# Order of the per-tile Pool work in phase A: layer-norm statistics, head-norm statistics and modulation row stores

A Trainium2 kernel in raw Bass, reviewed for correctness before it was run.

## The reference

~~~python
import jax, jax.numpy as jnp
from jax import lax
import numpy as np
D_MODEL = 1024
BATCH = 1
SEQ = 1024
DEPTH = 1
GRID_W = 64
CTX_LEN = 256
HEAD_DIM = 64
N_Q_HEADS = 12
N_KV_HEADS = 4
Q_PER_KV = N_Q_HEADS // N_KV_HEADS
ATTN_WIDTH = N_Q_HEADS * HEAD_DIM
KV_WIDTH = N_KV_HEADS * HEAD_DIM
N_FOURIER_GROUPS = 4
FOURIER_GROUP_DIM = 64
FOURIER_WIDTH = N_FOURIER_GROUPS * FOURIER_GROUP_DIM
MIX_WIDTH = FOURIER_WIDTH + ATTN_WIDTH
IN_WIDTH = FOURIER_WIDTH + ATTN_WIDTH + 2 * KV_WIDTH
Q_BLOCK = 128
ROPE_BASE = 10000.0
N_EXPERTS = 16
EC_CAPACITY_FACTOR = 2
D_EXPERT = 2048
N_MOD = 6
NORM_EPS = 1e-6
kernel_name = "hymba_fnet_gqa_ec_moe_dit"
def rms_norm(x, g):
    xf = x.astype(jnp.float32)
    y = xf * lax.rsqrt(jnp.mean(xf * xf, axis=-1, keepdims=True) + NORM_EPS)
    return (y * g.astype(jnp.float32)).astype(x.dtype)
def modulate(x, g, shift, scale):
    return rms_norm(x, g) * (1 + scale) + shift
def split_projection(p):
    f = p[..., :FOURIER_WIDTH]
    q = p[..., FOURIER_WIDTH:FOURIER_WIDTH + ATTN_WIDTH]
    k = p[..., FOURIER_WIDTH + ATTN_WIDTH:FOURIER_WIDTH + ATTN_WIDTH + KV_WIDTH]
    v = p[..., FOURIER_WIDTH + ATTN_WIDTH + KV_WIDTH:]
    return f, q, k, v
def fourier_mix(f, w_four):
    B, N = f.shape[:2]
    fg = f.reshape(B, N, N_FOURIER_GROUPS, FOURIER_GROUP_DIM).astype(jnp.float32)
    y = jnp.fft.fftn(fg, axes=(1, 3), norm="ortho").real.astype(f.dtype)
    y = jnp.einsum('bngc,gcd->bngd', y, w_four)
    return y.reshape(B, N, FOURIER_WIDTH)
def rope_1d(x, pos):
    half = x.shape[-1] // 2
    freqs = ROPE_BASE ** (-jnp.arange(half, dtype=jnp.float32) / half)
    ang = pos.astype(jnp.float32)[:, None] * freqs[None, :]
    cos = jnp.cos(ang)[None, :, None, :]
    sin = jnp.sin(ang)[None, :, None, :]
    x1 = x[..., :half].astype(jnp.float32)
    x2 = x[..., half:].astype(jnp.float32)
    return jnp.concatenate([x1 * cos - x2 * sin, x1 * sin + x2 * cos], axis=-1).astype(x.dtype)
def axial_rope(x, row, col):
    h = HEAD_DIM // 2
    return jnp.concatenate([rope_1d(x[..., :h], row), rope_1d(x[..., h:], col)], axis=-1)
def heads(t, n_heads, g):
    B, N = t.shape[:2]
    return rms_norm(t.reshape(B, N, n_heads, HEAD_DIM), g)
def gqa_block(qi, k_all, v_all):
    s = jnp.einsum('bqkgd,bskd->bkgqs', qi, k_all).astype(jnp.float32) * (HEAD_DIM ** -0.5)
    p = jax.nn.softmax(s, axis=-1).astype(v_all.dtype)
    return jnp.einsum('bkgqs,bskd->bqkgd', p, v_all)
def latent_attention(q, k_lat, v_lat, k_ctx, v_ctx):
    B, N = q.shape[:2]
    k_all = jnp.concatenate([k_lat, k_ctx], axis=1)
    v_all = jnp.concatenate([v_lat, v_ctx], axis=1)
    nb = N // Q_BLOCK
    qb = q.reshape(B, nb, Q_BLOCK, N_KV_HEADS, Q_PER_KV, HEAD_DIM).swapaxes(0, 1)
    o = lax.map(lambda qi: gqa_block(qi, k_all, v_all), qb)
    return o.swapaxes(0, 1).reshape(B, N, ATTN_WIDTH)
def context_attention(q, k, v):
    B, L = q.shape[:2]
    qg = q.reshape(B, L, N_KV_HEADS, Q_PER_KV, HEAD_DIM)
    return gqa_block(qg, k, v).reshape(B, L, ATTN_WIDTH)
def expert_choice_ffn(h, w_router, w_gate, w_up, w_down):
    B, N, D = h.shape
    cap = EC_CAPACITY_FACTOR * N // N_EXPERTS
    aff = jax.nn.softmax(jnp.einsum('bnd,de->bne', h, w_router).astype(jnp.float32), axis=-1)
    gates, idx = lax.top_k(aff.swapaxes(1, 2), cap)
    bidx = jnp.arange(B)[:, None, None]
    xe = h[bidx, idx]
    hid = jax.nn.silu(jnp.einsum('becd,edf->becf', xe, w_gate)) * jnp.einsum('becd,edf->becf', xe, w_up)
    ye = jnp.einsum('becf,efd->becd', hid, w_down) * gates[..., None].astype(h.dtype)
    return jnp.zeros_like(h).at[bidx, idx].add(ye)
def setup_inputs(seed: int = 0) -> dict:
    key = jax.random.key(seed)
    ks = jax.random.split(key, 20)
    f32 = jnp.float32
    nrm = lambda k, shp, s: jax.random.normal(k, shp, f32) * s
    return {
        "x": nrm(ks[0], (BATCH, SEQ, D_MODEL), 1.0),
        "c": nrm(ks[1], (BATCH, D_MODEL), 1.0),
        "ctx": nrm(ks[2], (BATCH, CTX_LEN, D_MODEL), 1.0),
        "c_ctx": nrm(ks[3], (D_MODEL,), 1.0),
        "w_mod": nrm(ks[4], (DEPTH, D_MODEL, N_MOD * D_MODEL), 0.5 * D_MODEL ** -0.5),
        "b_mod": nrm(ks[5], (DEPTH, N_MOD * D_MODEL), 0.02),
        "norm_mix_g": 1.0 + nrm(ks[6], (DEPTH, D_MODEL), 0.1),
        "norm_ffn_g": 1.0 + nrm(ks[7], (DEPTH, D_MODEL), 0.1),
        "w_in": nrm(ks[8], (DEPTH, D_MODEL, IN_WIDTH), D_MODEL ** -0.5),
        "w_four": nrm(ks[9], (DEPTH, N_FOURIER_GROUPS, FOURIER_GROUP_DIM, FOURIER_GROUP_DIM), FOURIER_GROUP_DIM ** -0.5),
        "q_norm_g": 1.0 + nrm(ks[10], (DEPTH, HEAD_DIM), 0.1),
        "k_norm_g": 1.0 + nrm(ks[11], (DEPTH, HEAD_DIM), 0.1),
        "w_out": nrm(ks[12], (DEPTH, MIX_WIDTH, D_MODEL), MIX_WIDTH ** -0.5),
        "w_router": nrm(ks[13], (DEPTH, D_MODEL, N_EXPERTS), D_MODEL ** -0.5),
        "w_gate": nrm(ks[14], (DEPTH, N_EXPERTS, D_MODEL, D_EXPERT), D_MODEL ** -0.5),
        "w_up": nrm(ks[15], (DEPTH, N_EXPERTS, D_MODEL, D_EXPERT), D_MODEL ** -0.5),
        "w_down": nrm(ks[16], (DEPTH, N_EXPERTS, D_EXPERT, D_MODEL), D_EXPERT ** -0.5),
        "final_norm_g": 1.0 + nrm(ks[17], (D_MODEL,), 0.1),
    }
def reference(x, c, ctx, c_ctx, w_mod, b_mod, norm_mix_g, norm_ffn_g, w_in, w_four,
              q_norm_g, k_norm_g, w_out, w_router, w_gate, w_up, w_down, final_norm_g):
    B, N, _ = x.shape
    rows = N // GRID_W
    row = jnp.repeat(jnp.arange(rows, dtype=jnp.int32), GRID_W)
    col = jnp.tile(jnp.arange(GRID_W, dtype=jnp.int32), rows)
    for l in range(DEPTH):
        last = l == DEPTH - 1
        mod_x = (jax.nn.silu(c) @ w_mod[l] + b_mod[l])[:, None, :]
        mod_c = (jax.nn.silu(c_ctx) @ w_mod[l] + b_mod[l])[None, None, :]
        sh1, sc1, g1, sh2, sc2, g2 = jnp.split(mod_x, N_MOD, axis=-1)
        csh1, csc1, cg1, csh2, csc2, cg2 = jnp.split(mod_c, N_MOD, axis=-1)
        hx = modulate(x, norm_mix_g[l], sh1, sc1)
        hc = modulate(ctx, norm_mix_g[l], csh1, csc1)
        fx, qx, kx, vx = split_projection(hx @ w_in[l])
        fc, qc, kc, vc = split_projection(hc @ w_in[l])
        qx = axial_rope(heads(qx, N_Q_HEADS, q_norm_g[l]), row, col)
        kx = axial_rope(heads(kx, N_KV_HEADS, k_norm_g[l]), row, col)
        vx = vx.reshape(B, N, N_KV_HEADS, HEAD_DIM)
        kc = heads(kc, N_KV_HEADS, k_norm_g[l])
        vc = vc.reshape(B, ctx.shape[1], N_KV_HEADS, HEAD_DIM)
        attn_x = latent_attention(qx, kx, vx, kc, vc)
        four_x = fourier_mix(fx, w_four[l])
        x = x + g1 * (jnp.concatenate([four_x, attn_x], axis=-1) @ w_out[l])
        x = x + g2 * expert_choice_ffn(modulate(x, norm_ffn_g[l], sh2, sc2),
                                       w_router[l], w_gate[l], w_up[l], w_down[l])
        if not last:
            qc = heads(qc, N_Q_HEADS, q_norm_g[l])
            attn_c = context_attention(qc, kc, vc)
            four_c = fourier_mix(fc, w_four[l])
            ctx = ctx + cg1 * (jnp.concatenate([four_c, attn_c], axis=-1) @ w_out[l])
            ctx = ctx + cg2 * expert_choice_ffn(modulate(ctx, norm_ffn_g[l], csh2, csc2),
                                                w_router[l], w_gate[l], w_up[l], w_down[l])
    return rms_norm(x, final_norm_g)
_drawn_inputs = setup_inputs
def setup_inputs(seed=0):
    import zlib
    import numpy as np
    out = dict(_drawn_inputs(seed))
    spreads = {}
    factors = {'ctx': 8.0,
     'c_ctx': 3.504,
     'b_mod': 4.156,
     'norm_mix_g': 4.409,
     'norm_ffn_g': 3.05,
     'q_norm_g': 8.0,
     'k_norm_g': 8.0}
    for name, (base, spread) in spreads.items():
        noise = np.random.default_rng([zlib.crc32(name.encode()), seed]).standard_normal(out[name].shape)
        drawn = base * np.exp(spread * noise) if base else spread * noise
        out[name] = __import__('jax').numpy.asarray(drawn.astype(out[name].dtype))
    for name, factor in factors.items():
        out[name] = (out[name] * factor).astype(out[name].dtype)
    return out
~~~

## The kernel before

This version deadlocked:

~~~text
DeadlockException: Deadlock detected!
simulate(): machine quiescent with 17 timeline(s) still parked — deadlock:
  core 0 I-115: parked on SemWait { wait: SyncWait { sync_type: semaphore, id: 136, ant_name: Some("a_qlo_done"), wait_mode: sem_ge_imm, wait_value: Some(1), wait_reg: None }, receive_overhead_ns: 0 }
  core 0 I-1535: parked on SemWait { wait: SyncWait { sync_type: semaphore, id: 116, ant_name: Some("a_xn_done"), wait_mode: sem_ge_imm, wait_value: Some(4), wait_reg: None }, receive_overhead_ns: 12 }
  core 0 I-275: parked on SemWait { wait: SyncWait { sync_type: semaphore, id: 130, ant_name: Some("a_ss16_done"), wait_mode: sem_ge_imm, wait_value: Some(2), wait_reg: None }, receive_overhead_ns: 35 }
  core 0 I-277: parked on DeviceAcquire { device: Engine { engine: Pool, component: WAIT_STAGE }, role: OTHER, parts: DeviceParts { mask: 65535, mode: 0 } }
  core 0 I-279: parked on DeviceAcquire { device: Engine { engine: Pool, component: WAIT_STAGE }, role: OTHER, parts: DeviceParts { mask: 65535, mode: 0 } }
  core 0 I-281: parked on DeviceAcquire { device: Engine { engine: Pool, component: WAIT_STAGE }, role: OTHER, parts: DeviceParts { mask: 65535, mode: 0 } }
  core 0 I-283: parked on DeviceAcquire { device: Engine { engine: Pool, component: WAIT_STAGE }, role: OTHER, parts: DeviceParts { mask: 65535, mode: 0 } }
[cut]
~~~

Parts that the change does not touch are left out, as marked.

~~~python
from contextlib import ExitStack
import numpy as np
import concourse.bass as bass
from concourse import mybir
P = 128
D = 1024
N = 1024
L = 256
HD = 64
NQ, NKV = 12, 4
REP = NQ // NKV
FG, FD = 4, 64
FW = FG * FD
QW, KW = NQ * HD, NKV * HD
IN = FW + QW + 2 * KW
QK = QW + KW
NH = NQ + NKV
E = 16
DE = 2048
CAP = 2 * N // E
GRID = 64
EPS = 1e-6
ROOT = float(D) ** 0.5
KD = D // P
TL, TC = N // P, L // P
TS = TL + TC
KEYS = N + L
HALF = N // 2
UC = 512
UM = 256
SCALE = HD ** -0.5 * HD
# ... lines 32 to 34 left out
ALU = mybir.AluOpType
ACT = mybir.ActivationFunctionType
AX = mybir.AxisListType.X
INPUTS = ["x", "c", "ctx", "c_ctx", "b_mod", "norm_mix_g", "norm_ffn_g", "w_four",
          "q_norm_g", "k_norm_g", "w_out", "w_router", "final_norm_g"]
def constants():
    n, m = np.arange(N // 2)[:, None], np.arange(N // 2)[None, :]
    m = np.concatenate([m[:, 0::2], m[:, 1::2]], 1)
    turn = 2 * np.pi * ((n * m) % N) / N
    sines = np.sin(turn)
    sines[:, 0] = 1 - 2 * (n[:, 0] % 2)
    dft = np.stack([np.cos(turn), sines]).astype(np.float32)
    dft = dft.reshape(2, 2, TL // 4, P, N // 2).transpose(0, 1, 3, 2, 4)
    a = 2 * np.pi * np.outer(np.arange(FD), np.arange(FD)) / FD
    scale = 1 / np.sqrt(N * FD)
    two = np.eye(P // FD)
    chan = np.stack([np.kron(two, np.cos(a) * scale), np.kron(two, -np.sin(a) * scale),
                     np.kron(two, np.sin(a) * scale)]).astype(np.float32)
    half = HD // 4
    freqs = (10000.0 ** (-np.arange(half, dtype=np.float32) / np.float32(half))).astype(np.float32)
    pos = np.arange(N)
    ang = [np.float32(p)[:, None] * freqs[None] for p in (pos // GRID, pos % GRID)]
    cos = np.concatenate([f(x.astype(np.float32)) for x in ang for f in (np.cos, np.cos)], 1)
    sin = np.concatenate([s * np.sin(x.astype(np.float32)) for x in ang for s in (-1, 1)], 1)
    rope = np.stack([cos, sin]).astype(np.float32).reshape(2, TL, P, HD).transpose(2, 0, 1, 3).reshape(P, 2 * TL * HD)
    return {"dft": dft, "chan": chan, "rope": rope}
def column_units(w, n):
    return w.reshape(KD, P, w.shape[1] // n, n).transpose(2, 1, 0, 3).reshape(w.shape[1] // n, P, KD * n)
def expert_weights(w_gate, w_up, w_down):
    j = DE // UC
    g, u = (w.reshape(E, 2, KD // 2, P, j, UC).transpose(0, 4, 1, 3, 2, 5).reshape(E, j, 2, P, KD * UC // 2) for w in (w_gate, w_up))
    d = w_down.reshape(E, j, 2, UC // P // 2, P, D).transpose(0, 1, 2, 4, 3, 5).reshape(E, j, 2, P, UC // P // 2 * D)
    return np.stack([g, u, d], axis=2)
def build(nc, a, out):
    ctx = ExitStack()
    def dram(name, shape, dt):
        return nc.dram_tensor(name, shape, dt, kind="Internal").ap()
    def sem(name):
        return ctx.enter_context(nc.semaphore(name))
    def sb(name, shape, dt=F32, where=ctx):
        return where.enter_context(nc.sbuf_tensor(name, shape, dt))
    x_d = a["x"].rearrange("b (t p) d -> (b t) p d", p=P)
    ctx_d = a["ctx"].rearrange("b (t p) d -> (b t) p d", p=P)
    out_d = out.rearrange("b (t p) d -> (b t) p d", p=P)
    w_mod, w_in = a["w_mod"], a["w_in"]
    def row(v):
        return v.partition_broadcast(P)
    q_d = dram("q_scratch", [TL, NQ, HD, 2 * P], F32)
    mod_d = dram("mod_scratch", [4 * D], F32)
    h2_d = dram("h2_scratch", [N, D], F32)
    acc_d = dram("acc_scratch", [N, D], F32)
    with ctx:
        psum = ctx.enter_context(nc.psum_tensor("banks", [P, 8, 512], F32))
        ident = sb("ident", [P, P])
        ones = sb("ones", [P, P])
        G1, SH2, SC2, G2 = range(4)
        eps_c = sb("eps_c", [P, 2])
        K = ExitStack()
        ks = sb("ks", [P, NKV, KEYS], F32R, K)
        vs = sb("vs", [P, TS, NKV, 2, HD], F32R, K)
        f_tok = sb("f_tok", [P, TL, FW], F32, K)
        unit_in = nc_phase_a(nc, sem, a, psum, ident, ones, eps_c, ks, vs, f_tok, q_d, mod_d, x_d, ctx_d, w_mod, w_in)
        y_t = sb("y_t", [P, 2, N], F32, K)
        rows = ctx.enter_context(nc.sbuf_tensor("rows", [P, 4, D], F32, side="right"))
        aff = ctx.enter_context(nc.sbuf_tensor("aff", [E, N], F32, side="right"))
        nc_phase_b(nc, ctx, sem, sb, a, K, psum, ident, ones, rows, aff, eps_c, ks, vs, f_tok, y_t,
                   q_d, mod_d, h2_d, acc_d, x_d)
        K.close()
        nc_phase_m(nc, ctx, sem, sb, a, psum, ident, rows, aff, eps_c, h2_d, acc_d, out_d, unit_in)
def after(eng, sem_, v):
    if not (isinstance(v, int) and v <= 0):
        eng.wait_ge(sem_, v)
def nc_phase_a(nc, sem, a, psum, ident, ones, eps_c, ks, vs, f_tok, q_d, mod_d, x_d, ctx_d, w_mod, w_in):
    KB = 1024
    base = (nc.sbuf_base + 63) // 64 * 64
    def at(name, shape, dt, off):
        return nc.alloc_sbuf_tensor_at(name, shape, dt, offset=base + off)
    NCH = IN // UC
    CW = KD * UC
    HALF_UNIT = KD * UM // 2
    RING = 3
    w_hi = at("a_w_hi", [P, NCH, KD, UC], F32R, 0)
    w_raw = at("a_w_raw", [P, NCH, KD, UC], F32, 48 * KB)
    w_lo = at("a_w_lo", [P, NCH, KD, UC], F32R, 48 * KB)
    h_hi = [at(f"a_h_hi{i}", [P, KD, P], F32R, (96 + 4 * i) * KB) for i in range(2)]
    h_lo = [at(f"a_h_lo{i}", [P, KD, P], F32R, (104 + 4 * i) * KB) for i in range(2)]
    h_f = [at(f"a_h_f{i}", [P, KD, P], F32, (104 + 4 * i) * KB) for i in range(2)]
    prj = at("a_prj", [P, QK], F32, 112 * KB)
    qkn = at("a_qkn", [P, QK], F32, 116 * KB)
    ring = [at(f"a_ring{i}", [P, HALF_UNIT], F32, (120 + 4 * i) * KB) for i in range(RING)]
    xt = at("a_xt", [P, D], F32, 132 * KB)
    sq = at("a_sq", [P, QK], F32, 136 * KB)
    rope = at("a_rope", [P, 2, TL, HD], F32, 140 * KB)
    qst = at("a_qst", [P, 8, 2, P], F32R, 144 * KB)
    c_rows = at("a_c_rows", [2, 2 * D], F32, 144 * KB)
    acc = [at(f"a_acc{i}", [P, UM], F32, (152 + i) * KB) for i in range(2)]
    junk = at("a_junk", [P, D], mybir.dt.bfloat16, 154 * KB)
    small = 156 * KB
    g_qk = at("a_g_qk", [P, 2, HD], F32, small)
    vec = at("a_vec", [5 * KD, P], F32, small + 512)
    c_sig = at("a_c_sig", [P, KD, 2], F32, small + 1024)
    bg_col = at("a_bg_col", [P, 3 * KD], F32, small + 1088)
    mod_col = at("a_mod_col", [P, 2, 2, KD], F32, small + 1184)
    stat = at("a_stat", [P, 2, 4], F32, small + 1312)
    ss = at("a_ss", [P, 4, NH], F32, small + 1344)
    bm_col, g_col = bg_col[:, 0:2 * KD], bg_col[:, 2 * KD:3 * KD]
    slot_at = (16, 24, 0, 8, 96, 104, 112, 120)
    slot = [at(f"a_slot{i}", [P, KD, UM], F32, o * KB) for i, o in enumerate(slot_at)]
    s = {n: sem("a_" + n) for n in (
        "ident_done", "small_in", "kv_tab", "rope_in", "vec_t", "silu_done", "c_row_done", "c_col_done", "cols_done", "unit_used",
        "wh_done", "wl_done", "x_in", "ss_done", "mean_done", "rstd_done", "xn_done", "xT_done", "hf_done", "hh_done", "hl_done",
        "pj0", "pj1", "pj2", "ev0", "ev1", "ev2", "sq_done", "v_done", "g_done", "ss16_done", "eps_done", "rstd16_done", "rope_done",
        "qt_done", "qhi_done", "qlo_done", "q_out", "k_out", "mod_used", "row_mm", "row_ev", "row_out", "preset",
        "dve_order", "pool_order")}
    unit_in = [sem(f"a_unit_in{i}") for i in range(8)]
    w_raw_in = [sem(f"a_w_raw_in{i}") for i in range(NCH)]
    ring_in = [sem(f"a_ring_in{i}") for i in range(RING)]
    NC_UNITS, NR_UNITS = 2 * D // UM, 4 * D // UM
    XT, PJ, QT, MB = 0, 2, 5, 7
    def lat(n):
        return n >= TC
    def qt_count(n):
        return min(n, TC) + 2 * max(n - TC, 0)
    def w_parts(c):
        return 2 * (2, 1, 0).index(c)
    def units_of(n):
        return (2 * (n - TC), 2 * (n - TC) + 1) if lat(n) else ()
    with nc.Block() as block:
        @block.sync
        def _(sp):
            for r, v in ((0, a["c"].rearrange("b (k p) -> (b k) p", p=P)), (KD, a["c_ctx"].rearrange("(k p) -> k p", p=P)),
                         (2 * KD, a["b_mod"][0][0:2 * D].rearrange("(k p) -> k p", p=P)),
                         (4 * KD, a["norm_mix_g"][0].rearrange("(k p) -> k p", p=P))):
                sp.dma_start(vec[r:r + v.shape[0], :], v).then_inc(s["small_in"], 16)
            for u in range(NC_UNITS):
                sp.dma_start(slot[u][:, :, :].rearrange("p k n -> p (k n)"), w_mod[u]).then_inc(unit_in[u], 16)
            for c in (2, 1, 0):
                sp.dma_start(w_raw[:, c, :, :].rearrange("p k n -> p (k n)"), w_in[c]).then_inc(w_raw_in[c], 16)
                if c == 2:
                    sp.dma_start(g_qk[:, 0, :], a["q_norm_g"][0].partition_broadcast(P)).then_inc(s["kv_tab"], 16)
                    sp.dma_start(g_qk[:, 1, :], a["k_norm_g"][0].partition_broadcast(P)).then_inc(s["kv_tab"], 16)
            sp.dma_start(rope[:, :, :, :].rearrange("p a t d -> p (a t d)"), a["rope"]).then_inc(s["rope_in"], 16)
            sp.dma_start(mod_d, a["b_mod"][0][2 * D:6 * D]).then_inc(s["preset"], 16)
            def load(i):
                if i < RING:
                    sp.wait_ge(s["unit_used"], NC_UNITS)
                else:
                    sp.wait_ge(s["mod_used"], i - RING + 1)
                half = w_mod[NC_UNITS + i // 2][:, i % 2 * HALF_UNIT:(i % 2 + 1) * HALF_UNIT]
                sp.dma_start(ring[i % RING][:, :], half).then_inc(ring_in[i % RING], 16)
            def store(n):
                sp.wait_ge(s["qlo_done"], qt_count(n + 1))
                for par in range(2):
                    rows_ = slice(par * HD, (par + 1) * HD)
                    if lat(n):
                        sp.dma_start(q_d[n - TC].rearrange("(j b) d n -> b d j n", b=2)[par],
                                     qst[rows_, 0:6, :, :].rearrange("p j a n -> p j (a n)").bitcast(F32)).then_inc(s["q_out"], 16)
                    for h in range(2):
                        sp.dma_start(ks[h * HD:(h + 1) * HD, par:NKV:2, n * P:(n + 1) * P].bitcast(F32), qst[rows_, 6:8, h, :].bitcast(F32)).then_inc(s["k_out"], 16)
            for n in range(TS + 2):
                units = units_of(n) if n < TS else ()
                for i in range(2 * units[0], 2 * units[0] + 3) if units else ():
                    load(i)
                if n >= 2:
                    store(n - 2)
                if units:
                    load(2 * units[0] + 3)
            sp.wait_ge(s["q_out"], 32 * TL)
            sp.wait_ge(s["k_out"], 64 * TS)
        @block.gpsimd
        def _(pool):
            pool.memset(ident[:, :], 0.0).then_inc(s["pool_order"], 1)
            pool.memset(ones[:, :], 1.0)
            pool.memset(eps_c[:, 0:1], -0.5)
            pool.memset(eps_c[:, 1:2], EPS * D)
            pool.wait_ge(s["pool_order"], 1)
            pool.affine_select(out=ident[:, :], in_=ident[:, :], compare_op=ALU.not_equal, fill=1.0,
                               base=0, pattern=[[-1, P]], channel_multiplier=1).then_inc(s["ident_done"], 1)
            pool.memset(ss[:, 2, :], -0.5)
            pool.memset(ss[:, 3, :], EPS * HD).then_inc(s["eps_done"], 1)
            pool.wait_ge(s["eps_done"], 1)
            def rstd(n):
                st = stat[:, n % 2, :]
                pool.wait_ge(s["ss_done"], n + 1)
                pool.tensor_tensor(st[:, 1:2], st[:, 0:1], eps_c[:, 1:2], ALU.add).then_inc(s["mean_done"], 1)
                pool.wait_ge(s["mean_done"], n + 1)
                pool.tensor_tensor(st[:, 2:3], st[:, 1:2], eps_c[:, 0:1], ALU.pow).then_inc(s["rstd_done"], 1)
            def squares(n):
                c0 = 0 if lat(n) else QW
                pool.wait_ge(s["ev2"], n + 1)
                after(pool, s["rope_done"], n)
                pool.tensor_tensor(sq[:, c0:QK], prj[:, c0:QK], prj[:, c0:QK], ALU.mult).then_inc(s["sq_done"], 1)
            def rstd16(n):
                h0 = 0 if lat(n) else NQ
                pool.wait_ge(s["ss16_done"], n + 1)
                pool.tensor_tensor(ss[:, 1, h0:NH], ss[:, 0, h0:NH], ss[:, 3, h0:NH], ALU.add).then_inc(s["eps_done"], 1)
                pool.wait_ge(s["eps_done"], n + 2)
                pool.tensor_tensor(ss[:, 0, h0:NH], ss[:, 1, h0:NH], ss[:, 2, h0:NH], ALU.pow).then_inc(s["rstd16_done"], 1)
            def row_out(u):
                if u == 0:
                    pool.wait_ge(s["preset"], 16)
                pool.wait_ge(s["row_ev"], u + 1)
                pool.dma_start(mod_d[u * UM:(u + 1) * UM].unsqueeze(0), acc[u % 2][0:1, :], accum_op=ALU.add).then_inc(s["row_out"], 16)
            rstd(0)
            for n in range(TS + 1):
                if n >= 1:
                    squares(n - 1)
                    rstd16(n - 1)
                    for u in units_of(n - 1)[1:]:
                        row_out(u)
                if n + 1 < TS:
                    rstd(n + 1)
                if n < TS:
                    for u in units_of(n)[:1]:
                        row_out(u)
            pool.wait_ge(s["row_out"], 16 * NR_UNITS)
        @block.scalar
        def _(act):
            def load_x(n):
                after(act, s["xT_done"], 2 * n)
                act.dma_start(xt[:, :], ctx_d[n] if n < TC else x_d[n - TC]).then_inc(s["x_in"], 16)
            def square(n):
                act.wait_ge(s["x_in"], 16 * (n + 1))
                after(act, s["xn_done"], n - 1)
                act.activation(junk[:, :], xt[:, :], ACT.Square, accum_out=stat[:, n % 2, 0:1]).then_inc(s["ss_done"], 1)
            def normal(n):
                act.wait_ge(s["rstd_done"], n + 1)
                act.activation(xt[:, :], xt[:, :], ACT.Identity, scale=stat[:, n % 2, 2:3]).then_inc(s["xn_done"], 1)
            def turn(n, half):
                j = 0 if lat(n) else 1
                act.wait_ge(s["xT_done"], 2 * n + half + 1)
                if half == 0:
                    after(act, s["pj2"], n - 1)
                    if n == 0:
                        act.wait_ge(s["cols_done"], 2)
                for k in range(4 * half, 4 * half + 4):
                    i = act.activation(h_f[n % 2][:, k, :], psum[:, XT + half, k % 4 * P:(k % 4 + 1) * P], ACT.Identity,
                                       scale=mod_col[:, 0, j, k:k + 1], bias=mod_col[:, 1, j, k:k + 1])
                i.then_inc(s["hf_done"], 1)
            def high(n):
                act.wait_ge(s["hf_done"], 2 * n + 2)
                act.activation(h_hi[n % 2][:, :, :], h_f[n % 2][:, :, :], ACT.Copy).then_inc(s["hh_done"], 1)
            def weights(c, half):
                act.wait_ge(w_raw_in[c], 16)
                if c < 2:
                    act.wait_ge(s["unit_used"], 2 if c == 1 else 4)
                k = slice(4 * half, 4 * half + 4)
                act.activation(w_hi[:, c, k, :], w_raw[:, c, k, :], ACT.Copy).then_inc(s["wh_done"], 1)
            def out1(n):
                act.wait_ge(s["pj1"], n - TC + 1)
                after(act, s["g_done"], n)
                after(act, s["sq_done"], n)
                act.activation(prj[:, 256:768], psum[:, PJ + 1, :], ACT.Copy).then_inc(s["ev1"], 1)
            def out0(n):
                act.wait_ge(s["pj0"], n - TC + 1)
                act.activation(f_tok[:, n - TC, :], psum[:, PJ, 0:FW], ACT.Copy)
                act.activation(prj[:, 0:256], psum[:, PJ, FW:UC], ACT.Copy).then_inc(s["ev0"], 1)
            def out2(n):
                act.wait_ge(s["pj2"], n + 1)
                if not lat(n):
                    after(act, s["g_done"], n)
                    after(act, s["sq_done"], n)
                act.activation(prj[:, QW:QK], psum[:, PJ + 2, 0:KW], ACT.Copy)
                act.activation(vs[:, n, :, 0, :], psum[:, PJ + 2, KW:2 * KW].rearrange("p (h d) -> p h d", d=HD), ACT.Copy).then_inc(s["ev2"], 1)
            def queries(n):
                after(act, s["k_out"], 64 * n)
                after(act, s["q_out"], 32 * (n - TC))
                for b in range(0 if lat(n) else 1, 2):
                    c0 = 0 if lat(n) or b == 0 else 2 * P
                    act.wait_ge(s["qt_done"], qt_count(n) + (b + 1 if lat(n) else 1))
                    act.activation(qst[:, 4 * b + c0 // P:4 * b + 4, 0, :],
                                   psum[:, QT + b, c0:].rearrange("p (h n) -> p h n", n=P), ACT.Copy).then_inc(s["qhi_done"], 1)
            def row(u):
                act.wait_ge(s["row_mm"], u + 1)
                act.activation(acc[u % 2][0:1, :], psum[0:1, MB, 0:UM], ACT.Copy).then_inc(s["row_ev"], 1)
            load_x(0)
            act.wait_ge(s["vec_t"], 1)
            act.activation(c_sig[:, :, :].rearrange("p k j -> p j k"),
                           psum[:, 6, 0:2 * KD].rearrange("p (j k) -> p j k", k=KD), ACT.Silu).then_inc(s["silu_done"], 1)
            square(0)
            normal(0)
            for u in range(NC_UNITS):
                act.wait_ge(s["unit_used"], u + 1)
                act.activation(c_rows[:, u * UM:(u + 1) * UM], psum[0:2, 2 + u % 2, 0:UM], ACT.Copy).then_inc(s["c_row_done"], 1)
                if u >= NC_UNITS - 2:
                    weights(2, u - NC_UNITS + 2)
            turn(0, 0)
            turn(0, 1)
            high(0)
            load_x(1)
            square(1)
            for n in range(TS + 2):
                if 1 <= n <= TS:
                    out2(n - 1)
                if n + 1 < TS:
                    normal(n + 1)
                if n >= 2:
                    queries(n - 2)
                if n < TC:
                    for half in range(2):
                        weights(1 - n, half)
                if n < TS and lat(n):
                    out1(n)
                if 1 <= n <= TS:
                    for u in units_of(n - 1)[1:]:
                        row(u)
                if n + 1 < TS:
                    turn(n + 1, 0)
                if n < TS and lat(n):
                    out0(n)
                if n + 1 < TS:
                    turn(n + 1, 1)
                    if n + 2 < TS:
                        load_x(n + 2)
                    high(n + 1)
                if n < TS:
                    for u in units_of(n)[:1]:
                        row(u)
                if n + 2 < TS:
                    square(n + 2)
        @block.vector
        def _(dve):
            order = [0]
            def link(ins):
                order[0] += 1
                ins.then_inc(s["dve_order"], 1)
                dve.wait_ge(s["dve_order"], order[0])
            def hv(ap):
                return ap.rearrange("p (h d) -> p h d", d=HD)
            def weights(c, half):
                dve.wait_ge(s["wh_done"], w_parts(c) + half + 1)
                k = slice(4 * half, 4 * half + 4)
                dve.tensor_tensor(w_lo[:, c, k, :], w_raw[:, c, k, :], w_hi[:, c, k, :].bitcast(F32), ALU.subtract).then_inc(s["wl_done"], 1)
            def low(n):
                dve.wait_ge(s["hh_done"], n + 1)
                dve.tensor_tensor(h_lo[n % 2][:, :, :], h_f[n % 2][:, :, :], h_hi[n % 2][:, :, :].bitcast(F32), ALU.subtract).then_inc(s["hl_done"], 1)
            def values(n):
                dve.wait_ge(s["ev2"], n + 1)
                dve.tensor_tensor(vs[:, n, :, 1, :], hv(psum[:, PJ + 2, KW:2 * KW]), vs[:, n, :, 0, :].bitcast(F32), ALU.subtract).then_inc(s["v_done"], 1)
            def scaled(n):
                if n == 0:
                    dve.wait_ge(s["kv_tab"], 32)
                after(dve, s["qt_done"], qt_count(n))
                if lat(n):
                    dve.tensor_tensor(hv(qkn[:, 0:QW]), hv(prj[:, 0:QW]), g_qk[:, 0, :].unsqueeze(1).broadcast_to([P, NQ, HD]), ALU.mult)
                dve.tensor_tensor(hv(qkn[:, QW:QK]), hv(prj[:, QW:QK]),
                                  g_qk[:, 1, :].unsqueeze(1).broadcast_to([P, NKV, HD]), ALU.mult).then_inc(s["g_done"], 1)
            def sums(n):
                c0, h0 = (0, 0) if lat(n) else (QW, NQ)
                dve.wait_ge(s["sq_done"], n + 1)
                dve.tensor_reduce(ss[:, 0, h0:NH], hv(sq[:, c0:QK]), AX, ALU.add).then_inc(s["ss16_done"], 1)
            def rotate(n):
                c0, h0 = (0, 0) if lat(n) else (QW, NQ)
                dve.wait_ge(s["rstd16_done"], n + 1)
                ins = dve.tensor_tensor(hv(qkn[:, c0:QK]), hv(qkn[:, c0:QK]),
                                        ss[:, 0, h0:NH].unsqueeze(2).broadcast_to([P, NH - h0, HD]), ALU.mult)
                if not lat(n):
                    ins.then_inc(s["rope_done"], 1)
                    return
                link(ins)
                t = n - TC
                if t == 0:
                    dve.wait_ge(s["rope_in"], 16)
                q5 = qkn[:, :].rearrange("p (h g s d) -> p h g s d", g=2, s=2, d=HD // 4)
                r5 = sq[:, :].rearrange("p (h g s d) -> p h g s d", g=2, s=2, d=HD // 4)
                for half in range(2):
                    tab = rope[:, 1, t, :].rearrange("p (g s d) -> p g s d", g=2, s=2)[:, :, half, :]
                    ins = dve.tensor_tensor(r5[:, :, :, half, :], q5[:, :, :, 1 - half, :],
                                            tab.unsqueeze(1).broadcast_to([P, NH, 2, HD // 4]), ALU.mult)
                link(ins)
                link(dve.tensor_tensor(hv(qkn[:, :]), hv(qkn[:, :]), rope[:, 0, t, :].unsqueeze(1).broadcast_to([P, NH, HD]), ALU.mult))
                dve.tensor_tensor(qkn[:, :], qkn[:, :], sq[:, :], ALU.add).then_inc(s["rope_done"], 1)
            def queries(n):
                for b in range(0 if lat(n) else 1, 2):
                    c0 = 0 if lat(n) or b == 0 else 2 * P
                    dve.wait_ge(s["qhi_done"], qt_count(n) + (b + 1 if lat(n) else 1))
                    j = slice(4 * b + c0 // P, 4 * b + 4)
                    dve.tensor_tensor(qst[:, j, 1, :], psum[:, QT + b, c0:].rearrange("p (h n) -> p h n", n=P),
                                      qst[:, j, 0, :].bitcast(F32), ALU.subtract).then_inc(s["qlo_done"], 1)
            def modulation(u, half):
                i = 2 * u + half
                dve.wait_ge(ring_in[i % RING], 16 * (i // RING + 1))
                if half == 0:
                    after(dve, s["row_out"], 16 * (u - 1))
                else:
                    dve.wait_ge(s["mod_used"], i)
                for k in range(4):
                    w = ring[i % RING][:, k * UM:(k + 1) * UM]
                    c = c_sig[:, 4 * half + k, 0:1]
                    if half == 0 and k == 0:
                        ins = dve.tensor_scalar(acc[u % 2][:, :], w, c, None, ALU.mult)
                    else:
                        ins = dve.scalar_tensor_tensor(out=acc[u % 2][:, :], in0=w, scalar=c, in1=acc[u % 2][:, :], op0=ALU.mult, op1=ALU.add)
                    if k < 3:
                        link(ins)
                ins.then_inc(s["mod_used"], 1)
            dve.wait_ge(s["silu_done"], 1)
            link(dve.tensor_copy(bg_col[:, :], psum[:, 6, 2 * KD:5 * KD]))
            link(dve.tensor_scalar(g_col, g_col, ROOT, None, ALU.mult))
            for half in range(2):
                weights(2, half)
            dve.wait_ge(s["c_col_done"], 1)
            cols = psum[:, 7, 0:4 * KD].rearrange("p (m k j) -> p m j k", k=KD, j=2)
            for j in range(2):
                dve.tensor_tensor(mod_col[:, 1, j, :], cols[:, 0, j, :], bg_col[:, 0:KD], ALU.add)
                link(dve.tensor_tensor(mod_col[:, 0, j, :], cols[:, 1, j, :], bg_col[:, KD:2 * KD], ALU.add))
                dve.scalar_tensor_tensor(out=mod_col[:, 0, j, :], in0=mod_col[:, 0, j, :], scalar=1.0,
                                         in1=g_col, op0=ALU.add, op1=ALU.mult).then_inc(s["cols_done"], 1)
            low(0)
            for n in range(TS + 2):
                if 1 <= n <= TS:
                    values(n - 1)
# ... lines 447 to 544 left out
def nc_phase_b(nc, ctx, sem, sb, a, K, psum, ident, ones, rows, aff, eps_c, ks, vs, f_tok, y_t,
               q_d, mod_d, h2_d, acc_d, x_d):
    G1, SH2, SC2, G2 = range(4)
    F = ExitStack()
    TH, HB = TL // 2, HALF // 2
# ... lines 550 to 625 left out
    B = ExitStack()
# ... lines 627 to 654 left out
    CH = [(0, 512), (512, 1024), (1024, KEYS)]
    NCH = len(CH)
    NS = NCH * NQ
    KT = TS
    NT = KT * NKV
    PTB, OB, MB = 4, 6, 7
# ... lines 661 to 694 left out
    with nc.Block() as block:
# ... lines 696 to 729 left out
        def _(pool):
            def step(t, prev, cur):
# ... lines 732 to 736 left out
                for i in range(NQ):
                    if i in fl:
                        G = 4 * t + fl[i]
# ... lines 740 to 769 left out
        def _(act):
            def step(t, prev, cur):
                use = use_numbers(prev, cur)
                fl = flushes(prev, cur)
                for i in range(NQ):
                    its = items(i, prev, cur)
                    ex = behind(t, i, prev, cur)
                    for c in range(NCH + 1):
# ... lines 778 to 787 left out
                        if c == 0 and i in fl:
                            G = 4 * t + fl[i]
# ... lines 790 to 826 left out
        def _(dve):
            def step(t, prev, cur):
# ... lines 829 to 837 left out
                for i in range(NQ):
                    its = items(i, prev, cur)
                    for c in range(NCH + 1):
# ... lines 841 to 853 left out
                        if c == 0 and i in fl:
                            G = 4 * t + fl[i]
# ... lines 856 to 899 left out
        def _(pe):
            def step(t, prev, cur):
# ... lines 902 to 915 left out
                for i in range(NQ):
                    its = items(i, prev, cur)
                    for c in range(NCH + 1):
# ... lines 919 to 946 left out
                        if c == 0 and i in fl:
                            G = 4 * t + fl[i]
# ... lines 949 to 980 left out
def nc_phase_m(nc, ctx, sem, sb, a, psum, ident, rows, aff, eps_c, h2_d, acc_d, out_d, unit_in):
    G1, SH2, SC2, G2 = range(4)
    M = ExitStack()
    CH = KD * UC // 2
    NJ = DE // UC
    NK = UC // P
# ... lines 987 to 989 left out
    EH = H2 + E
# ... lines 991 to 1015 left out
    s = {n: sem("m_" + n) for n in (
        "top_order", "cand_zero", "cand_done", "merged", "carried", "top_done", "top_t", "cols_done", "idx_g", "x_in", "x_mm", "x_a", "x_b",
        "gate_mm", "up_mm", "sil_done", "hid_done", "ht_mm", "ht_done", "down_mm", "y_done", "y_out", "sel_done",
        "hi_done", "lo_done", "d_hi_done", "d_lo_done", "h_lo_done", "fg_in", "a_done", "mean", "rstd", "norm_done")}
    raw_in = [[sem(f"raw_in{w}{c}") for c in range(2)] for w in range(3)]
    NX = TL
    xa_in = unit_in
    xa_out = sem("xa_out")
    Y, HB, XB = 4, 6, 7
# ... lines 1025 to 1034 left out
    with nc.Block() as block:
# ... lines 1036 to 1060 left out
        def _(pool):
# ... lines 1062 to 1097 left out
            for t in range(TL):
                pool.wait_ge(s["a_done"], t + 1)
                pool.tensor_tensor(fst[:, t, 1:2], fst[:, t, 0:1], eps_c[:, 1:2], ALU.add).then_inc(s["mean"], 1)
                pool.wait_ge(s["mean"], t + 1)
                pool.tensor_tensor(fst[:, t, 2:3], fst[:, t, 1:2], eps_c[:, 0:1], ALU.pow).then_inc(s["rstd"], 1)
        @block.scalar
        def _(act):
# ... lines 1105 to 1166 left out
        def _(dve):
# ... lines 1168 to 1251 left out
            for t in range(TL):
                dve.wait_ge(s["rstd"], t + 1)
                dve.scalar_tensor_tensor(out=xa[t][:, :], in0=xa[t][:, :], scalar=fst[:, t, 2:3], in1=fgain[:, :],
                                         op0=ALU.mult, op1=ALU.mult).then_inc(s["norm_done"], 1)
# ... lines 1256 to 1328 left out
def kernel(**inputs):
# ... lines 1330 to 1334 left out
    for name, v in {**{n: inputs[n] for n in INPUTS}, "w_exp": experts, "w_mod": column_units(np.asarray(inputs["w_mod"])[0], UM),
# ... lines 1336 to 1338 left out
        args[name] = nc.dram_tensor(f"in_{name}", v.shape, mybir.dt.from_np(v.dtype), kind="ExternalInput").ap()
    out = nc.dram_tensor("out", (1, N, D), F32, kind="ExternalOutput").ap()
# ... lines 1341 to 1343 left out
~~~

## The change

Phase A pipelines ten token tiles over five engines, and Pool computes two kinds of reciprocal root: one per token for the input norm (`rstd`) and one per head for q and k (`squares`, `rstd16`). The change issues `rstd(n + 1)` at the head of Pool's trip `n`, ahead of the head statistics of tile `n - 1`. ScalarE can then normalise tile `n + 1` early in its own trip, without waiting for Pool to finish the previous tile's q and k work. The arithmetic, the buffers and the semaphore counts stay as they were.

~~~diff
--- before.py
+++ after.py
@@ -236,15 +236,15 @@
                 pool.wait_ge(s["row_ev"], u + 1)
                 pool.dma_start(mod_d[u * UM:(u + 1) * UM].unsqueeze(0), acc[u % 2][0:1, :], accum_op=ALU.add).then_inc(s["row_out"], 16)
             rstd(0)
             for n in range(TS + 1):
+                if n + 1 < TS:
+                    rstd(n + 1)
                 if n >= 1:
                     squares(n - 1)
                     rstd16(n - 1)
                     for u in units_of(n - 1)[1:]:
                         row_out(u)
-                if n + 1 < TS:
-                    rstd(n + 1)
                 if n < TS:
                     for u in units_of(n)[:1]:
                         row_out(u)
             pool.wait_ge(s["row_out"], 16 * NR_UNITS)
~~~

## The check

The check is the build for the chip, then a run in the instruction-level simulator with its race detector on. The run must end, and the outputs must be finite and agree with the reference within bounds. The ways it can end:

A. it passes
B. a data race: two accesses to the same memory (SBUF, PSUM or DRAM) that nothing orders, a PSUM bank conflict among them
C. a semaphore race: a wait that different increments can meet, or an increment or clear that is not ordered with a wait and can change what the wait sees
D. deadlock or hang: instructions wait on each other for ever, whether the build finds the cycle, the simulator stops, or the run times out
E. NaN or inf turns up in an output or on the way
F. wrong values: finite, but they differ from the reference by more than the check allows
G. a read of memory that was never written or still holds another tile's data, or an access out of bounds
H. the build refuses the kernel: no space, an operand or instruction that the hardware rules do not allow, or a check of the builder such as low-precision accumulation
I. the chip stops the program with an error

## The review, before the run

**The old cycle.** Pool was parked on `ss16_done >= 2`, which is `rstd16(1)`. `squares(1)` had already passed its wait on `ev2`, so ScalarE had finished `out2(1)` and stood at `normal(3)`, needing `rstd_done >= 4`. The old Pool issued `rstd(3)` only after `rstd16(1)`. That needs DVE `sums(1)`, and DVE is held by `qhi_done`. That lies behind ScalarE's `queries(0)`, which follows `normal(3)`. The loop is closed.

**Does the move open it?** `rstd(3)` now needs only `ss_done >= 4`, from `square(3)`. ScalarE issues that at the end of its trip 1, before `out2(1)`, so it had already run in the parked state. `normal(3)` can go, then `xn_done` reaches 4 and the transposes can proceed.

**Can the move add a new cycle?** In trip `n`, `rstd(n+1)` waits for `square(n+1)`, the last item of ScalarE's trip `n-1`. The next item, `squares(n-1)`, waits for `ev2 >= n`, produced by `out2(n-1)` in ScalarE's trip `n`. That comes later on the same in-order engine. The moved wait is therefore always weaker than the one behind it.

**Later trips.** `normal(n+1)` now depends on Pool's trip `n-1`: `rstd16(n-2)`, the second row store of `n-2` and the first of `n-1`. ScalarE's `row` calls for both stores precede `normal(n+1)`. `rstd16(n-2)` has one more trip of slack than before. For `n = TS` the guard `n + 1 < TS` skips `rstd`; total calls are 1 + 9 = 10.

**`stat` reuse.** `rstd(n+1)` overwrites the column that `normal(n-1)` reads, since both use the same parity. `square(n+1)` waits for `xn_done >= n`, and `rstd(n+1)` waits for that square, so the order does not rest on Pool's program order. `square(n+2)` likewise waits for `normal(n)`.

**`ss`, `sq`, `prj`.** `squares` keeps its wait on `rope_done`, `rstd16` on `ss16_done`, and `out1`/`out2` on `g_done` and `sq_done`. None relied on `rstd` sitting after them. `eps_done` starts at 1 and rises once per `rstd16`, which matches the wait of `n + 2`. `mean_done` and `rstd_done` belong to `rstd` alone, so the interleaving cannot confuse a count.

**`xt`.** `load_x(n)` waits for `xT_done >= 2n`, and `normal` follows the square of the same tile. This is safe.

**Stores.** Each tile adds 64 to `k_out` and, if latent, 32 to `q_out`. The waits `64 * n` and `32 * (n - TC)` match. `qlo_done` follows `qt_count`.

**Weight ring.** `load(4t+3)` sits behind `store(n-2)`, so DVE must run `queries(n-2)` before the last half of the second unit. That order is in lines not shown, and the change does not alter it.

**`row_out`.** Modulation of unit `u` waits for `16 * (u - 1)` while the DMA of `u - 1` may already be in flight on the same semaphore. The Trainium skill's page "DMA: Bandwidth & Descriptors" warns that two DMAs in flight on one semaphore can satisfy a wait early. This exposure predates the edit, and Pool still separates the two stores by `row_ev`.

**Numerics and space.** No operand, shape, dtype or address changes.

**Least trust.** The TensorE program and the rest of the DVE loop are not visible, so a second cycle among `qt`, `queries`, modulation and the ring cannot be closed line by line. The parked run also never reached the latent tiles' full path. The edit itself only removes a constraint, and the removed order protected no buffer that was found.

Chances: A 0.70, B 0.07, C 0.03, D 0.13, E 0.01, F 0.04, G 0.01, H 0.005, I 0.005.

Forecast: A.

## The result

The version failed with a semaphore race.

~~~text
SemaphoreRace: Pool (I-299) increments semaphore 142:a_row_out from 32 to 48 and is not ordered after DVE (I-917)'s wait for it >= 32, which can be met by Pool (I-297) (incremented it to 32) and also by this update: on hardware the wait may pass after either.
~~~

## The repair

A later version passed the same check. Against the failing version:

~~~diff
--- before.py
+++ after.py
@@ -138,24 +138,25 @@
     stat = at("a_stat", [P, 2, 4], F32, small + 1312)
     ss = at("a_ss", [P, 4, NH], F32, small + 1344)
     bm_col, g_col = bg_col[:, 0:2 * KD], bg_col[:, 2 * KD:3 * KD]
     slot_at = (16, 24, 0, 8, 96, 104, 112, 120)
     slot = [at(f"a_slot{i}", [P, KD, UM], F32, o * KB) for i, o in enumerate(slot_at)]
     s = {n: sem("a_" + n) for n in (
         "ident_done", "small_in", "kv_tab", "rope_in", "vec_t", "silu_done", "c_row_done", "c_col_done", "cols_done", "unit_used",
         "wh_done", "wl_done", "x_in", "ss_done", "mean_done", "rstd_done", "xn_done", "xT_done", "hf_done", "hh_done", "hl_done",
         "pj0", "pj1", "pj2", "ev0", "ev1", "ev2", "sq_done", "v_done", "g_done", "ss16_done", "eps_done", "rstd16_done", "rope_done",
-        "qt_done", "qhi_done", "qlo_done", "q_out", "k_out", "mod_used", "row_mm", "row_ev", "row_out", "preset",
+        "qt_done", "qhi_done", "qlo_done", "q_out", "k_out", "mod_used", "row_mm", "row_ev", "preset",
         "dve_order", "pool_order")}
     unit_in = [sem(f"a_unit_in{i}") for i in range(8)]
     w_raw_in = [sem(f"a_w_raw_in{i}") for i in range(NCH)]
     ring_in = [sem(f"a_ring_in{i}") for i in range(RING)]
     NC_UNITS, NR_UNITS = 2 * D // UM, 4 * D // UM
+    row_out_done = [sem(f"a_row_out{i}") for i in range(2)]
     XT, PJ, QT, MB = 0, 2, 5, 7
     def lat(n):
         return n >= TC
     def qt_count(n):
         return min(n, TC) + 2 * max(n - TC, 0)
     def w_parts(c):
         return 2 * (2, 1, 0).index(c)
     def units_of(n):
         return (2 * (n - TC), 2 * (n - TC) + 1) if lat(n) else ()
@@ -228,32 +229,33 @@
                 h0 = 0 if lat(n) else NQ
                 pool.wait_ge(s["ss16_done"], n + 1)
                 pool.tensor_tensor(ss[:, 1, h0:NH], ss[:, 0, h0:NH], ss[:, 3, h0:NH], ALU.add).then_inc(s["eps_done"], 1)
                 pool.wait_ge(s["eps_done"], n + 2)
                 pool.tensor_tensor(ss[:, 0, h0:NH], ss[:, 1, h0:NH], ss[:, 2, h0:NH], ALU.pow).then_inc(s["rstd16_done"], 1)
             def row_out(u):
                 if u == 0:
                     pool.wait_ge(s["preset"], 16)
                 pool.wait_ge(s["row_ev"], u + 1)
-                pool.dma_start(mod_d[u * UM:(u + 1) * UM].unsqueeze(0), acc[u % 2][0:1, :], accum_op=ALU.add).then_inc(s["row_out"], 16)
+                pool.dma_start(mod_d[u * UM:(u + 1) * UM].unsqueeze(0), acc[u % 2][0:1, :], accum_op=ALU.add).then_inc(row_out_done[u % 2], 16)
             rstd(0)
             for n in range(TS + 1):
                 if n + 1 < TS:
                     rstd(n + 1)
                 if n >= 1:
                     squares(n - 1)
                     rstd16(n - 1)
                     for u in units_of(n - 1)[1:]:
                         row_out(u)
                 if n < TS:
                     for u in units_of(n)[:1]:
                         row_out(u)
-            pool.wait_ge(s["row_out"], 16 * NR_UNITS)
+            for i in range(2):
+                pool.wait_ge(row_out_done[i], 16 * NR_UNITS // 2)
         @block.scalar
         def _(act):
             def load_x(n):
                 after(act, s["xT_done"], 2 * n)
                 act.dma_start(xt[:, :], ctx_d[n] if n < TC else x_d[n - TC]).then_inc(s["x_in"], 16)
             def square(n):
                 act.wait_ge(s["x_in"], 16 * (n + 1))
                 after(act, s["xn_done"], n - 1)
                 act.activation(junk[:, :], xt[:, :], ACT.Square, accum_out=stat[:, n % 2, 0:1]).then_inc(s["ss_done"], 1)
@@ -409,19 +411,19 @@
                     c0 = 0 if lat(n) or b == 0 else 2 * P
                     dve.wait_ge(s["qhi_done"], qt_count(n) + (b + 1 if lat(n) else 1))
                     j = slice(4 * b + c0 // P, 4 * b + 4)
                     dve.tensor_tensor(qst[:, j, 1, :], psum[:, QT + b, c0:].rearrange("p (h n) -> p h n", n=P),
                                       qst[:, j, 0, :].bitcast(F32), ALU.subtract).then_inc(s["qlo_done"], 1)
             def modulation(u, half):
                 i = 2 * u + half
                 dve.wait_ge(ring_in[i % RING], 16 * (i // RING + 1))
                 if half == 0:
-                    after(dve, s["row_out"], 16 * (u - 1))
+                    after(dve, row_out_done[u % 2], 16 * (u // 2))
                 else:
                     dve.wait_ge(s["mod_used"], i)
                 for k in range(4):
                     w = ring[i % RING][:, k * UM:(k + 1) * UM]
                     c = c_sig[:, 4 * half + k, 0:1]
                     if half == 0 and k == 0:
                         ins = dve.tensor_scalar(acc[u % 2][:, :], w, c, None, ALU.mult)
                     else:
                         ins = dve.scalar_tensor_tensor(out=acc[u % 2][:, :], in0=w, scalar=c, in1=acc[u % 2][:, :], op0=ALU.mult, op1=ALU.add)
~~~

## Which parts matter

Each of these was run through the same check:

- only the part of the repair at lines 153 to 153 (from `XT, PJ, QT, MB = 0, 2, 5, 7`) of the failing version: failed with a semaphore race, as before
- the repair without its part at lines 147 to 147 (from `"qt_done", "qhi_done", "qlo_done", "q_out", "k_out", "mod_used", "row_`) of the failing version: passed the check

## Why

**The fault.** The sixteen row stores of phase A all count on one semaphore. Two of them can be in flight while DVE waits for a value in the middle of the count.

Pool's `row_out(u)` ends in `.then_inc(s["row_out"], 16)`, so store `u` takes the semaphore from 16u to 16(u + 1). Before rewriting `acc[u % 2]`, DVE's `modulation(u, 0)` runs `after(dve, s["row_out"], 16 * (u - 1))`. That is meant to say that stores 0 to `u - 2` have ended.

**The numbers.** A wait for 32 means 16(u - 1) = 32, so I-917 is the wait of `modulation(3, 0)`, which protects `acc[1]`. The update to 32 (I-297) is store 1, the last reader of `acc[1]`. The update from 32 to 48 (I-299) is store 2, which reads `acc[0]`.

**Why nothing orders store 2 after that wait.**
- Pool trip `n` issues the second unit of tile `n - 1`, then the first unit of tile `n`. With `TC` = 2, trip 3 issues `row_out(1)` and then `row_out(2)`.
- Between them stands only `pool.wait_ge(s["row_ev"], u + 1)`, here `row_ev >= 3`. Pool does not wait for store 1 to end.
- `row_ev` reaches 3 through ScalarE's `row(2)`, which follows the work on unit 2. For unit 2, DVE waited only for 16, which is store 0.
- `modulation(3, 0)` reuses `acc[1]`, which unit 2 does not touch, and, as the tool found, store 2 is not ordered after its wait.

Store 2 can therefore add to the semaphore while store 1 is unfinished. In the tool's words, "on hardware the wait may pass after either".

**What the edit did.** By reading, it did not create the race. In the old order `rstd(4)` stood between the two stores. It waits for `square(4)`, at the end of ScalarE's trip 2, and `row(2)` comes in trip 3, so `row_ev >= 3` already implied it. The old version had parked on `ss16_done >= 2`, which is `rstd16(1)`, before Pool's first row store. Clearing the deadlock exposed the race.

**The repair.** It gives each half of the `acc` pair its own semaphore.
- Store `u` increments `row_out_done[u % 2]`, and DVE waits for `16 * (u // 2)` on it. For u = 3 that is 16 on the odd semaphore, which only store 1 can supply.
- The next increment there is store 3. It needs `row_ev >= 4`, which follows `modulation(3)` and so follows the wait. The same holds for every unit.
- Pool's closing wait becomes 128 on each, since each takes eight stores.

This is a cure. The wait still names the last reader of the reused buffer, and no other store can meet it.

Adding the `row_out_done` list alone failed as before, because nothing used it. Leaving the name `row_out` in the list still passed, so its removal is tidying. The working parts are the list, the increment, the DVE wait and the closing wait. Leaving out any one of these was not run.

**Not settled.** The tool reported one pair. Whether the waits of even units also raced depends on the DVE loop's order, which is left out. Store 1 sits behind `rstd16(2)`, which may order it after `modulation(2, 0)`.

## On a chip

It could do harm: the Trainium skill's page "DMA: Bandwidth & Descriptors" says a DMA's 16 comes from separate engines, and that a later DMA's early completions can satisfy a wait meant for an earlier one on a shared semaphore. By the code, `modulation(3, 0)` could then overwrite `acc[1]` while store 1 still reads its first row, which would put wrong values into `mod_d`. Nothing shown ran on a chip, and since store 1 is issued before store 2 the likelihood is not shown.

## The review in hindsight

The review named the cause but chose another letter. It wrote that "Modulation of unit `u` waits for `16 * (u - 1)` while the DMA of `u - 1` may already be in flight on the same semaphore", cited the page that warns of it, and gave C 0.03.

The step that went wrong was the dismissal: "This exposure predates the edit, and Pool still separates the two stores by `row_ev`."

The first half is true, but it is a reason to dismiss the exposure only if the check had already accepted it. The old Pool was parked in `rstd16(1)`, in trip 2 ahead of `row_out(0)`, so no row store had been issued. An earlier version that stops before a line says nothing about that line.

The second half did not trace `row_ev`. It rises after the work on unit `u - 1`, which DVE finishes before it reaches the wait of unit `u`. It does not wait for store `u - 2` to end, and for u = 3 it does not follow the DVE wait. Putting u = 3 into the trip structure shows `row_out(1)` and `row_out(2)` back to back in Pool's trip 3, against a wait for 32.

The analysis of the move itself held: the repaired version keeps the new Pool order and passes.

## What to carry to other kernels

When a change clears a deadlock, review the code behind the old stopping point as if it were new, since the earlier run never reached it. For every DMA semaphore waited on at a value in the middle of its count, ask whether the next DMA can be issued before that wait has passed. Where two buffers are used in turn, a completion semaphore each is one cure; check that the next increment on each semaphore depends on the wait before it.
